# A change to a kernel

A Trainium2 kernel in Tile for eight cores. Each change is traced through the code before it is run; then its result is given, and at the end why.

## The inputs

From the reference program:

~~~python
D_MODEL = 2048
BATCH = 1
SEQ = 128
DEPTH = 2
DEC_BATCH = 1
DEC_SEQ = 512
PAST_LEN = 128
GRID_W = 64
N_HEADS = 16
N_KV_HEADS = 4
HEAD_DIM = 128
GROUP = N_HEADS // N_KV_HEADS
BRANCH = N_HEADS * HEAD_DIM
KV_W = N_KV_HEADS * HEAD_DIM
PROJ_W = 2 * BRANCH + 2 * KV_W
N_MIXERS = 2
N_WINDOW_LAYERS = (DEPTH + 1) // 2
WINDOW = 128
Q_BLOCK = 128
ROPE_THETA = 10000.0
EPS = 1e-6
NEG_INF = -1e30
kernel_name = "hybrid_dit_prefix_window_axial_gqa_step"
_drawn_inputs = setup_float32
def setup_float32(seed: int = 0) -> dict:
    key = jax.random.key(0)
    ks = jax.random.split(key, 14)
    f32 = jnp.float32
    cache_shape = (DEC_BATCH, DEPTH, PAST_LEN, N_KV_HEADS, HEAD_DIM)
    return {
        "x_prompt": jax.random.normal(ks[0], (BATCH, SEQ, D_MODEL), f32),
        "x_sample": jax.random.normal(ks[1], (DEC_BATCH, DEC_SEQ, D_MODEL), f32),
        "c": jax.random.normal(ks[2], (DEC_BATCH, D_MODEL), f32),
        "cache_k": jax.random.normal(ks[3], cache_shape, f32),
        "cache_v": jax.random.normal(ks[4], cache_shape, f32),
        "c_ctx": jax.random.normal(ks[5], (D_MODEL,), f32),
        "norm_g": 1.0 + 0.02 * jax.random.normal(ks[6], (DEPTH, D_MODEL), f32),
        "w_mod": 0.5 * D_MODEL ** -0.5 * jax.random.normal(ks[7], (DEPTH, D_MODEL, 3 * D_MODEL), f32),
        "b_mod": 0.02 * jax.random.normal(ks[8], (DEPTH, 3 * D_MODEL), f32),
        "w_in": D_MODEL ** -0.5 * jax.random.normal(ks[9], (DEPTH, D_MODEL, PROJ_W), f32),
        "q_norm_g": 1.0 + 0.02 * jax.random.normal(ks[10], (DEPTH, HEAD_DIM), f32),
        "k_norm_g": 1.0 + 0.02 * jax.random.normal(ks[11], (DEPTH, HEAD_DIM), f32),
        "sinks": jax.random.normal(ks[12], (N_WINDOW_LAYERS, N_HEADS), f32),
        "w_out": BRANCH ** -0.5 * jax.random.normal(ks[13], (DEPTH, BRANCH, D_MODEL), f32),
    }
def setup_float32(seed=0):
    import zlib
    import numpy as np
    out = dict(_drawn_inputs(seed))
    spreads = {}
    factors = {'cache_k': 5.351,
     'cache_v': 4.281,
     'norm_g': 2.9,
     'q_norm_g': 8.0,
     'k_norm_g': 2.82,
     'sinks': 8.0}
    for name, (base, spread) in spreads.items():
        noise = np.random.default_rng([zlib.crc32(name.encode()), seed]).standard_normal(out[name].shape)
        drawn = base * np.exp(spread * noise) if base else spread * noise
        out[name] = __import__('jax').numpy.asarray(drawn.astype(out[name].dtype))
    for name, factor in factors.items():
        out[name] = (out[name] * factor).astype(out[name].dtype)
    return out
def setup_inputs():
    return {k: jnp.asarray(v).astype(jnp.bfloat16) for k, v in setup_float32(0).items()}
~~~

## The kernel

This version passes the check below.

~~~python
import math
import numpy as np
import ml_dtypes
from concourse import mybir
import concourse.bass as bass
from concourse.libnrt import logical_to_physical_core_id
from concourse.replica_groups import get_dma_mask_from_physical
AF = mybir.ActivationFunctionType
ALU = mybir.AluOpType
AX = mybir.AxisListType
BF = mybir.dt.bfloat16
F32 = mybir.dt.float32
HF = mybir.dt.float16
P = 128
NC8 = 8
KT = 16
NCH = 5
EPS = 1e-6
NEG = -1e30
def input_shard_spec():
    r8 = ("core_a", "core_b", "hbm")
    r4 = ("core_a", "core_b")
    return {
        "x_prompt": (None, None, r8),
        "x_sample": (None, None, r8),
        "norm_g": (None, r8),
        "sinks": (None, r8),
        "cache_k": (None, None, None, r4, None),
        "cache_v": (None, None, None, r4, None),
        "w_out": (None, None, r8),
    }
def _consts():
    row = np.repeat(np.arange(8), 64).astype(np.float32)
    col = np.tile(np.arange(64), 8).astype(np.float32)
    inv = (np.float32(10000.0) ** (-np.arange(32, dtype=np.float32) / np.float32(32))).astype(np.float32)
    rang, cang = row[:, None] * inv, col[:, None] * inv
    t = np.zeros((P, 3, 5, 32), np.float32)
    for b in range(4):
        t[:, 0, b], t[:, 1, b] = np.cos(rang[b * P : (b + 1) * P]), np.sin(rang[b * P : (b + 1) * P])
    t[:, 0, 4], t[:, 1, 4] = np.cos(cang[:P]), np.sin(cang[:P])
    t[:, 2] = -t[:, 1]
    t = t.reshape(P, 480)
    i = np.arange(P)
    ident = np.eye(P, dtype=np.float32)
    prev = np.where(i[None, :] >= i[:, None], 0.0, NEG)
    nxt = np.where(i[None, :] <= i[:, None], 0.0, NEG)
    m = np.concatenate([ident, prev, nxt], axis=1)
    return np.ascontiguousarray(t.astype(np.float32)), np.ascontiguousarray(m.astype(ml_dtypes.bfloat16))
def kernel(tc, ins, outs):
    nc = tc.nc
    pid = nc.sync.partition_id()
    cs_np, m_np = _consts()
    cs_d = nc.inline_tensor(cs_np, name="rope_tab")
    m_d = nc.inline_tensor(m_np, name="mask_tab")
    sel_np = np.zeros((8, P, 4), np.float32)
    sel_np[0::2, :, 0], sel_np[1::2, :, 1], sel_np[0::2, :, 2] = 1.0, 1.0, -0.5
    sel_d = nc.inline_tensor(np.ascontiguousarray(sel_np.reshape(8 * P, 4)), name="sel_tab")
    pid_t = nc.tensor.partition_id()
    slot = (pid_t // 2) * 2
    def after(ins_, *deps):
        for d in deps:
            tc.add_manual_dep(
                ins_.ins, d.ins.name,
                mybir.DependencyInfo(mybir.DependencyClass.Sync, mybir.DependencyReason.DATA),
                reason="load pacing",
            )
    with (
        tc.sbuf_pool(name="const", bufs=1) as cp,
        tc.sbuf_pool(name="wt", bufs=1) as wp,
        tc.sbuf_pool(name="xch", bufs=1) as xp,
        tc.sbuf_pool(name="act", bufs=1) as ap_,
        tc.sbuf_pool(name="wk", bufs=2) as wk,
        tc.psum_pool(name="ps", bufs=1) as pp,
    ):
        h_all = [xp.tile([P, NC8, 2 * P], HF, name=f"hT_{c}") for c in range(NCH)]
        y_all = [xp.tile([P, NC8, 2 * P], HF, name=f"yT_{c}") for c in range(NCH)]
        hT = [h_all, h_all]
        yT = [y_all, y_all]
        ssq0_all = xp.tile([NC8, NCH * P], F32, name="ssq0_all")
        ssq1_all = [xp.tile([NC8, P], F32, name=f"ssq1_all{c}") for c in range(NCH)]
        kv_all = [xp.tile([P, NC8, P], HF, name=f"kv_all{c}") for c in range(NCH)]
        shared = [t[:] for t in h_all + y_all + ssq1_all + kv_all] + [ssq0_all[:]]
        nsem = 1 + 2 * NCH + 2 * NCH + NCH + 2 * NCH + NCH
        with (
            tc.collective(replica_groups=[list(range(8))], shared_outs=shared, sems=nsem) as cc,
            tc.manual_schedule(
                engines={
                    mybir.EngineType.PE, mybir.EngineType.DVE, mybir.EngineType.Activation,
                    mybir.EngineType.Pool, mybir.EngineType.SP,
                }
            ),
        ):
            sem_i = [0]
            def bcast(dst, src, pattern):
                s = cc.sems[sem_i[0]]
                sem_i[0] += 1
                inc = cc.remote_dma_broadcast_einops(dst, src, remote_sem=s, repeat=pattern)
                cc.wait_inc(s, inc, acquire=[dst])
            xtok = ap_.tile([P, NCH, 256], BF, name="xtok")
            nc.sync.dma_start(out=xtok[:, 0, :], in_=ins["x_prompt"][0])
            nc.sync.dma_start(out=xtok[:, 1:5, :], in_=ins["x_sample"][0].rearrange("(b p) c -> p b c", p=P))
            msk = cp.tile([P, 3 * P], BF, name="msk")
            ident, mprev, mnext = msk[:, 0:P], msk[:, P : 2 * P], msk[:, 2 * P : 3 * P]
            nc.scalar.dma_start(out=msk[:], in_=m_d[:, :])
            rows = cp.tile([36, P], BF, name="rows")
            rowsb = cp.tile([12, P], BF, name="rowsb")
            nc.scalar.dma_start(out=rows[0:16, :], in_=ins["c"][0].rearrange("(k p) -> k p", p=P))
            nc.scalar.dma_start(out=rows[16:32, :], in_=ins["c_ctx"].rearrange("(k p) -> k p", p=P))
            nc.scalar.dma_start(out=rows[32:36, :], in_=ins["norm_g"].rearrange("l (h p) -> (l h) p", p=P))
            wm = {}
            wq = [wp.tile([P, KT, 384], BF, name=f"wq{l}") for l in range(2)]
            wz, wo = {}, {}
            hist = []
            def paced(out, in_, depth=3):
                d = nc.sync.dma_start(out=out, in_=in_)
                if len(hist) >= depth:
                    after(d, hist[-depth])
                hist.append(d)
            def load_mod(l, whichs, depth=3):
                src = ins["w_mod"][l].rearrange("(k p) c -> p k c", p=P)
                if 2 in whichs:
                    wm[l, 2] = wp.tile([P, KT, 256], BF, name="wm_g")
                else:
                    wm[l, 0] = wp.tile([P, KT, 512], BF, name="wm_s")
                for w in whichs:
                    for k in range(0, KT, 4):
                        dst = wm[l, 2][:, k : k + 4, :] if w == 2 else wm[l, 0][:, k : k + 4, w * 256 : (w + 1) * 256]
                        paced(dst, src[:, k : k + 4, bass.ds(pid * 256 + w * 2048, 256)], depth)
            def load_wq(l, depths=(), half=None):
                depths = list(depths)
                src = ins["w_in"][l].rearrange("(k p) c -> p k c", p=P)
                for k in range(0, KT, 4):
                    if k == 8 and half is not None:
                        half()
                    r = slice(k, k + 4)
                    paced(wq[l][:, r, 0:256], src[:, r, bass.ds(pid * 256, 256)], depths.pop(0) if depths else 3)
                    paced(
                        wq[l][:, r, 256:384], src[:, r, bass.ds((pid // 2) * 128 + (pid % 2) * 512 + 4096, 128)],
                        depths.pop(0) if depths else 3,
                    )
            def load_wz(l, depth=3):
                src = ins["w_in"][l].rearrange("(k p) c -> p k c", p=P)
                wz[l] = wp.tile([P, KT, 256], BF, name="wz")
                for k in range(0, KT, 4):
                    paced(wz[l][:, k : k + 4, :], src[:, k : k + 4, bass.ds(pid * 256 + 2048, 256)], depth)
            def load_wo(l, depth=3):
                src = ins["w_out"][l].rearrange("(k p) c -> p k c", p=P)
                wo[l] = wp.tile([P, KT, 256], BF, name="wo")
                for k in range(0, KT, 4):
                    paced(wo[l][:, k : k + 4, :], src[:, k : k + 4, :], depth)
            load_mod(0, (0, 1), depth=5)
            for l in range(2):
                nc.sync.dma_start(
                    out=rowsb[6 * l : 6 * l + 6, :],
                    in_=ins["b_mod"][l].rearrange("(w r) -> w r", w=3)[:, bass.ds(pid * 256, 256)].rearrange(
                        "w (h p) -> w h p", p=P
                    ),
                )
            load_wz(0)
            cst = cp.tile([P, 3, 5, 32], F32, name="cst")
            gb = [cp.tile([P, 2, P], BF, name=f"gb{l}") for l in range(2)]
            snk = cp.tile([P, 2], BF, name="snk")
            sel = cp.tile([P, 4], F32, name="sel")
            nc.sync.dma_start(out=sel[:], in_=sel_d[bass.ds(pid * P, P), :])
            kctx = cp.tile([P, 2, P], BF, name="kctx")
            vctx = cp.tile([P, 2, P], BF, name="vctx")
            def load_gain(l):
                nc.sync.dma_start(out=gb[l][:, 0, :], in_=ins["q_norm_g"][l : l + 1, :].broadcast_to([P, P]))
                nc.sync.dma_start(out=gb[l][:, 1, :], in_=ins["k_norm_g"][l : l + 1, :].broadcast_to([P, P]))
            def load_ctx(l):
                nc.sync.dma_start(out=kctx[:, l, :], in_=ins["cache_k"][0, l, :, 0, :])
                nc.sync.dma_start(out=vctx[:, l, :], in_=ins["cache_v"][0, l, :, 0, :])
            load_gain(0)
            nc.sync.dma_start(out=snk[:], in_=ins["sinks"][0:1, :].broadcast_to([P, 2]))
            load_wq(0, (3, 3, 2, 2, 2, 2), half=lambda: nc.sync.dma_start(
                out=cst[:], in_=cs_d[:, :].rearrange("p (a b c) -> p a b c", a=3, b=5)))
            load_ctx(0)
            load_gain(1)
            load_ctx(1)
            nc.scalar.preload_act_table_set("natural_log_exp_and_others")
            eps2 = cp.tile([P, 3], F32, name="eps2")
            nc.vector.memset(eps2[:, 0:1], 2048.0 * EPS)
            nc.vector.memset(eps2[:, 1:2], 128.0 * EPS)
            nc.vector.memset(eps2[:, 2:3], 1.0)
            idh = cp.tile([P, P], HF, name="idh")
            nc.vector.tensor_copy(idh[:], ident)
            ones_b = cp.tile([P, P], BF, name="ones_b")
            nc.vector.memset(ones_b[:], 1.0)
            ones_f = cp.tile([NC8, P], F32, name="ones_f")
            nc.vector.memset(ones_f[:], 1.0)
            def ps(tag="pj", dt=HF):
                if tag == "pj":
                    return pp.tile([P, 512], F32, name="pj", bufs=2)
                if tag == "S":
                    return pp.tile([P, 1024], F32, name="S", bufs=2)
                if tag == "pt":
                    return pp.tile([P, 1024], dt, name="pt", bufs=2)
                if tag == "o":
                    return pp.tile([P, 512], F32, name="pt", bufs=2)
            x0T = ap_.tile([P, 2, NCH * P], BF, name="x0T")
            for g in range(0, 10, 5):
                pt = ps("pt", BF)
                for j in range(5):
                    nc.tensor.transpose(pt[:, j * P : (j + 1) * P], xtok[:, j, (g // 5) * P : (g // 5 + 1) * P], ident)
                nc.vector.tensor_copy(x0T[:, g // 5, :], pt[:, 0 : 5 * P])
            sq0 = ap_.tile([P, 2, NCH * P], BF, name="sq0")
            for h in range(2):
                nc.scalar.activation(sq0[:, h, :], x0T[:, h, :], AF.Square)
            row0 = cp.tile([1, NCH * P], F32, name="row0")
            for a, b in ((0, 512), (512, 640)):
                pr = ps()
                for h in range(2):
                    nc.tensor.matmul(pr[0:1, 0 : b - a], ones_b[:, 0:1], sq0[:, h, a:b], start=h == 0, stop=h == 1)
                nc.vector.tensor_copy(row0[:, a:b], pr[0:1, 0 : b - a])
            bcast(ssq0_all[:], row0[:], "R p f -> S (R p) f")
            pt = ps("pt", BF)
            nc.tensor.transpose(pt[:, 0:36], rows[:], ident[0:36, 0:36])
            vec = cp.tile([P, 48], F32, name="vec")
            nc.vector.tensor_copy(vec[:, 0:36], pt[:, 0:36])
            nc.vector.tensor_scalar(vec[:, 32:36], vec[:, 32:36], math.sqrt(2048.0), None, op0=ALU.mult)
            th_c = cp.tile([P, 32], F32, name="th_c")
            nc.vector.tensor_scalar(th_c[:], vec[:, 0:32], -80.0, None, op0=ALU.max)
            nc.scalar.activation(th_c[:], th_c[:], AF.Exp, scale=-1.0)
            nc.scalar.activation(th_c[:], th_c[:], AF.Ln, bias=eps2[:, 2:3])
            nc.scalar.activation(th_c[:], th_c[:], AF.Exp, scale=-1.0)
            sc = cp.tile([P, KT, 2], HF, name="sc")
            nc.vector.tensor_tensor(
                sc[:].rearrange("p k s -> p s k"), th_c[:].rearrange("p (s k) -> p s k", s=2),
                vec[:, 0:32].rearrange("p (s k) -> p s k", s=2), op=ALU.mult
            )
            def vecb():
                pt = ps("pt", BF)
                nc.tensor.transpose(pt[:, 0:12], rowsb[:], ident[0:12, 0:12])
                nc.vector.tensor_copy(vec[:, 36:48], pt[:, 0:12])
            modv = {}
            def mod_gemv(l, whichs, mid=None):
                pm = ps("o")
                for i, (w, h) in enumerate([(w, h) for w in whichs for h in range(2)]):
                    src = wm[l, 2] if w == 2 else wm[l, 0]
                    off = (0 if w == 2 else w * 256) + h * P
                    if i == 2 and mid is not None:
                        mid()
                    for k in range(KT):
                        nc.tensor.matmul(
                            pm[:, 2 * i : 2 * i + 2], src[:, k, off : off + P], sc[:, k, :], start=k == 0, stop=k == KT - 1
                        )
                n = 2 * len(whichs)
                m = cp.tile([P, n, 2], F32, name=f"mod{l}_{whichs[0]}")
                b0 = 36 + 6 * l + 2 * whichs[0]
                nc.vector.tensor_tensor(
                    m[:], pm[:, 0 : 2 * n].rearrange("p (i s) -> p i s", s=2),
                    vec[:, b0 : b0 + n].unsqueeze(2).broadcast_to([P, n, 2]), op=ALU.add,
                )
                return m
            def mod_ss(l, mid=None):
                m = mod_gemv(l, (0, 1), mid)
                a = cp.tile([P, 2, 2], F32, name=f"a{l}")
                for h in range(2):
                    gv = vec[:, 32 + 2 * l + h : 33 + 2 * l + h]
                    nc.vector.tensor_scalar(a[:, h, :], m[:, 2 + h, :], 1.0, gv, op0=ALU.add, op1=ALU.mult)
                modv[l] = (a, m)
            def mod_gate(l):
                m = mod_gemv(l, (2,))
                return m
            def rs_from(pss, n, name):
                rs = wk.tile([P, n], F32, name=name, bufs=2 if n == P else 1)
                nc.scalar.activation(rs[:], pss, AF.Ln, bias=eps2[:, 0:1])
                nc.scalar.activation(rs[:], rs[:], AF.Exp, scale=-0.5)
                return rs
            def h_own(l, c, xT, rs):
                a, m = modv[l]
                s = 1 if c == 0 else 0
                ho = wk.tile([P, 2, P], HF, name="ho", bufs=3)
                for h in range(2):
                    t = wk.tile([P, P], F32, name="ho_t", bufs=2)
                    nc.vector.scalar_tensor_tensor(t[:], xT[:, h, :], a[:, h, s : s + 1], rs, op0=ALU.mult, op1=ALU.mult)
                    nc.scalar.activation(ho[:, h, :], t[:], AF.Identity, bias=m[:, h, s : s + 1])
                bcast(hT[l][c][:], ho[:].rearrange("p a b -> p (a b)"), "R p f -> S p R f")
            rsb0 = []
            def rsb(a, b):
                pr = ps()
                nc.tensor.matmul(pr[:, 0 : b - a], ones_f[:], ssq0_all[:, a:b], start=True, stop=True)
                rsb0.append(rs_from(pr[:, 0 : b - a], b - a, "rs0" if a else "rs1"))
            def warm(n):
                w = ps("S")
                for i in range(n):
                    nc.tensor.matmul(w[:, 0:512], ident, wm[0, 0][:, i % 4, :], start=True, stop=True)
            warm(5)
            mod_ss(0, mid=lambda: (vecb(), rsb(0, 128)))
            h_own(0, 0, x0T[:, :, 0:P], rsb0[0][:])
            rsb(128, 640)
            warm(6)
            for c in range(1, NCH):
                rs = rsb0[1][:, (c - 1) * P : c * P] if c else rsb0[0][:]
                h_own(0, c, x0T[:, :, c * P : (c + 1) * P], rs)
            pend = [[], []]
            fill = []
            norms = {}
            def flush_norm():
                for key in list(norms):
                    norms.pop(key)()
            def defer(fn):
                pend[1].append(fn)
            def flush():
                pend[0], old = [], pend[0]
                for fn in old:
                    fn()
                pend[0], pend[1] = pend[1], []
            def tables(l):
                eng = nc.vector if l == 0 else nc.gpsimd
                g3 = cp.tile([P, 3, P], F32, name=f"g3_{l}")
                ta = cp.tile([P, 4, 3, P], F32, name="ta")
                tb = cp.tile([P, 4, 3, P], F32, name="tb")
                ops = []
                def gains():
                    eng.tensor_copy(g3[:, 0:2, :], gb[l][:, 0:1, :].broadcast_to([P, 2, P]))
                    eng.tensor_scalar(g3[:, 2, :], gb[l][:, 1, :], math.sqrt(128.0), sel[:, 0:1], op0=ALU.mult, op1=ALU.mult)
                ops.append(gains)
                gv = g3[:].rearrange("p h (a x f) -> p h a x f", a=2, x=2)
                def piece(dst, which, a, x, gx):
                    dv = dst[:].rearrange("p b h (a x f) -> p b h a x f", a=2, x=2)[:, :, :, a, x, :]
                    t = cst[:, which, 0:4, :] if a == 0 else cst[:, which, 4:5, :].broadcast_to([P, 4, 32])
                    t = t.unsqueeze(2).broadcast_to([P, 4, 3, 32])
                    g = gv[:, :, a, gx, :].unsqueeze(1).broadcast_to([P, 4, 3, 32])
                    eng.tensor_tensor(dv, t, g, op=ALU.mult)
                def ident_add(a, x):
                    dv = ta[:].rearrange("p b h (a x f) -> p b h a x f", a=2, x=2)[:, :, 2, a, x, :]
                    eng.tensor_scalar(dv, dv, sel[:, 1:2], None, op0=ALU.add)
                def gains1():
                    eng.tensor_scalar(g3[:, 2, :], g3[:, 2, :], sel[:, 1:2], None, op0=ALU.add)
                for a in range(2):
                    for x in range(2):
                        ops.append(lambda a=a, x=x: piece(ta, 0, a, x, x))
                        ops.append(lambda a=a, x=x: ident_add(a, x))
                        ops.append(lambda a=a, x=x: piece(tb, 2 if x == 0 else 1, a, x, 1 - x))
                ops.append(gains1)
                return g3, ta, tb, ops
            nsink = cp.tile([P, 2], F32, name="nsink")
            sinkf = cp.tile([P, 2], F32, name="sinkf")
            nc.vector.tensor_copy(sinkf[:], snk[:])
            nc.vector.tensor_scalar(nsink[:], snk[:], -1.0, None, op0=ALU.mult)
            def layer_attn_in(l):
                g3, ta, tb = tabs[l]
                st = {}
                st["kT"] = ap_.tile([P, 6, P], HF, name="kT")
                st["qT"] = [ap_.tile([P, 2, P], HF, name=f"qT{c}") for c in range(NCH)]
                st["sz"] = [ap_.tile([P, 2, P], BF, name=f"sz{c}") for c in range(NCH)]
                st["r3"] = [ap_.tile([P, 4], F32, name=f"r3_{c}") for c in range(NCH)]
                st["nr"] = [ap_.tile([P, 2], F32, name=f"nr_{c}") for c in range(NCH)]
                kT = st["kT"]
                last = {}
                def ctx():
                    pt = ps("pt", BF)
                    nc.tensor.transpose(pt[:, 0:P], kctx[:, l, :], ident)
                    nc.vector.tensor_copy(kT[:, 5, :], pt[:, 0:P])
                def pool_m2(c):
                    return l == 1 or c >= 3
                def swap_mult(eng, c):
                    qf = st["qf", c]
                    m2 = st["m2", c] = wk.tile([P, 3, P], F32, name="m2", bufs=2)
                    pv = qf[:].rearrange("p h (a x f) -> p (h a) x f", a=2, x=2)
                    tv = tb[:, c - 1].rearrange("p h (a x f) -> p (h a) x f", a=2, x=2)
                    mv = m2[:].rearrange("p h (a x f) -> p (h a) x f", a=2, x=2)
                    for x in range(2):
                        eng.tensor_tensor(mv[:, :, x, :], pv[:, :, 1 - x, :], tv[:, :, x, :], op=ALU.mult)
                def qkv(c):
                    if l == 1 and c:
                        while fill:
                            fill.pop(0)()
                    pj = ps()
                    st["pj", c] = pj
                    for k in range(KT):
                        last["qkv", c] = nc.tensor.matmul(
                            pj[:, 0:384], hT[l][c][:, k // 2, (k % 2) * P : (k % 2 + 1) * P], wq[l][:, k, :],
                            start=k == 0, stop=k == KT - 1,
                        )
                    qf = wk.tile([P, 3, P], F32, name="qf", bufs=2)
                    st["qf", c] = qf
                    nc.scalar.activation(qf[:].rearrange("p h d -> p (h d)"), pj[:, 0:384], AF.Copy)
                    r3 = st["r3"][c]
                    ss = wk.tile([P, 4], F32, name="ss", bufs=2)
                    junk = wk.tile([P, P], BF, name="junk", bufs=2)
                    for i in (2, 0, 1):
                        nc.scalar.activation(junk[:], qf[:, i, :], AF.Square, accum_out=ss[:, i : i + 1])
                    nc.scalar.activation(ss[:, 0:3], ss[:, 0:3], AF.Ln, bias=eps2[:, 1:2])
                    nc.scalar.activation(r3[:, 2:3], ss[:, 2:3], AF.Exp, scale=sel[:, 2:3])
                    nc.scalar.activation(r3[:, 0:2], ss[:, 0:2], AF.Exp, scale=-0.5)
                    if c and pool_m2(c):
                        swap_mult(nc.gpsimd, c)
                def post(c):
                    while fill:
                        fill.pop(0)()
                    qf = st["qf", c]
                    r3 = st["r3"][c]
                    qk = wk.tile([P, 3, P], HF, name="qk", bufs=3)
                    st["qk", c] = qk
                    if c == 0:
                        nc.vector.tensor_tensor(qk[:, 0:2, :], qf[:, 0:2, :], g3[:, 0:2, :], op=ALU.mult)
                        nc.vector.scalar_tensor_tensor(
                            qk[:, 2, :], qf[:, 2, :], r3[:, 2:3], g3[:, 2, :], op0=ALU.mult, op1=ALU.mult
                        )
                    else:
                        b = c - 1
                        if not pool_m2(c):
                            swap_mult(nc.vector, c)
                        m2 = st["m2", c]
                        m1 = wk.tile([P, 3, P], F32, name="m1", bufs=1)
                        nc.vector.tensor_tensor(m1[:], qf[:], ta[:, b], op=ALU.mult)
                        nc.vector.tensor_tensor(m1[:, 2, :], m1[:, 2, :], m2[:, 2, :], op=ALU.add)
                        nc.vector.tensor_scalar(qk[:, 2, :], m1[:, 2, :], r3[:, 2:3], None, op0=ALU.mult)
                        nc.vector.tensor_tensor(qk[:, 0:2, :], m1[:, 0:2, :], m2[:, 0:2, :], op=ALU.add)
                    bcast(kv_all[c][:], qk[:, 2, :], "R p f -> S p R f")
                    nc.vector.tensor_scalar(st["nr"][c][:], r3[:, 0:2], -1.0, None, op0=ALU.mult)
                def kvout():
                    kvb = wk.tile([P, NC8, P], BF, name="kvb", bufs=1)
                    nc.vector.tensor_copy(kvb[:], kv_all[0][:])
                    for i in range(2):
                        nc.sync.dma_start(
                            out=outs[2 + i][0, l],
                            in_=kvb[:].rearrange("p (j two) f -> p j two f", two=2)[:, :, i, :],
                        )
                def tr(c):
                    qk = st["qk", c]
                    pt = ps("pt")
                    for i in range(2):
                        nc.tensor.transpose(pt[:, i * P : (i + 1) * P], qk[:, i, :], idh[:])
                    nc.vector.tensor_copy(st["qT"][c][:].rearrange("p h t -> p (h t)"), pt[:, 0:256])
                def trk(c):
                    pt = ps("pt")
                    nc.tensor.transpose(pt[:, 0:P], kv_all[c][:, bass.ds(slot, 1), :].rearrange("p a b -> p (a b)"), idh[:])
                    nc.vector.tensor_copy(kT[:, c, :], pt[:, 0:P])
                def zproj(c):
                    pj = ps()
                    for h in range(2):
                        for k in range(KT):
                            last["z", c] = nc.tensor.matmul(
                                pj[:, h * P : (h + 1) * P], wz[l][:, k, h * P : (h + 1) * P],
                                hT[l][c][:, k // 2, (k % 2) * P : (k % 2 + 1) * P],
                                start=k == 0, stop=k == KT - 1,
                            )
                    th = wk.tile([P, 2, 256], F32, name="th", bufs=2)
                    nc.vector.tensor_scalar(th[:, 0, :], pj[:, 0:256], -80.0, None, op0=ALU.max)
                    nc.scalar.activation(th[:, 1, :], th[:, 0, :], AF.Exp, scale=-1.0)
                    nc.scalar.activation(th[:, 1, :], th[:, 1, :], AF.Ln, bias=eps2[:, 2:3])
                    nc.scalar.activation(th[:, 1, :], th[:, 1, :], AF.Exp, scale=-1.0)
                    defer(lambda: nc.gpsimd.tensor_tensor(
                        st["sz"][c][:].rearrange("p h t -> p (h t)"), th[:, 1, :], th[:, 0, :], op=ALU.mult
                    ))
                def keys(c):
                    if c == 0:
                        return [0], {}
                    if l == 0:
                        lo, hi = max(1, c - 1), min(4, c + 1)
                        masks = {}
                        if c - 1 >= 1:
                            masks[c - 1] = mprev
                        if c + 1 <= 4:
                            masks[c + 1] = mnext
                        return list(range(lo, hi + 1)) + [5], masks
                    return [1, 2, 3, 4, 5], {}
                def smax2(c):
                    slots, masks = keys(c)
                    n = len(slots) * P
                    S = ps("S")[:].rearrange("p (h k) -> p h k", h=2)
                    for h in range(2):
                        q = st["qT"][c][:, h, :]
                        j = 0
                        while j < len(slots):
                            s0 = slots[j]
                            if s0 in masks:
                                nc.tensor.matmul(S[:, h, j * P : (j + 1) * P], q, kT[:, s0, :], start=True, stop=False)
                                nc.tensor.matmul(S[:, h, j * P : (j + 1) * P], ident, masks[s0], start=False, stop=True)
                                j += 1
                                continue
                            e = j
                            while e < len(slots) and slots[e] == s0 + (e - j) and slots[e] not in masks:
                                e += 1
                            nc.tensor.matmul(
                                S[:, h, j * P : e * P], q, kT[:, s0 : s0 + e - j, :].rearrange("p a b -> p (a b)"),
                                start=True, stop=True,
                            )
                            j = e
                    rm = wk.tile([P, 10], F32, name="rm", bufs=6)
                    nc.vector.reduce_max(rm[:, 0:2], S[:, :, 0:n], axis=AX.X)
                    nc.vector.tensor_tensor(rm[:, 2:4], rm[:, 0:2], st["nr"][c][:], op=ALU.mult)
                    nc.vector.tensor_tensor(rm[:, 2:4], rm[:, 2:4], nsink[:], op=ALU.min)
                    nc.vector.tensor_tensor(rm[:, 6:8], rm[:, 2:4], sinkf[:], op=ALU.add)
                    st["S", c] = S, rm
                    flush_norm()
                def exps(c):
                    n = len(keys(c)[0]) * P
                    S, rm = st["S", c]
                    Pm = wk.tile([P, 2, 4 * P], HF, name="Pm", bufs=4)
                    for h in range(2):
                        nc.scalar.activation(
                            Pm[:, h, 0:n], S[:, h, 0:n], AF.Exp, bias=rm[:, 2 + h : 3 + h],
                            scale=st["r3"][c][:, h : h + 1], accum_out=rm[:, 4 + h : 5 + h],
                        )
                    nc.scalar.activation(rm[:, 8:10], rm[:, 6:8], AF.Exp)
                    st["Pm", c] = Pm
                    def norm():
                        nc.vector.tensor_tensor(rm[:, 4:6], rm[:, 4:6], rm[:, 8:10], op=ALU.add)
                        nc.vector.reciprocal(rm[:, 8:10], rm[:, 4:6])
                        for h in range(2):
                            nc.vector.tensor_scalar(Pm[:, h, 0:n], Pm[:, h, 0:n], rm[:, 8 + h : 9 + h], None, op0=ALU.mult)
                    norms[l, c] = norm
                def ptr2(c):
                    slots, _ = keys(c)
                    n = len(slots)
                    PT = st["PT", c] = wk.tile([P, 5, 2, P], HF, name="PT", bufs=2)
                    Pm = st["Pm", c]
                    if (l, c) in norms:
                        flush_norm()
                    pt = ps("pt")
                    for h in range(2):
                        for j in range(n):
                            nc.tensor.transpose(pt[:, (2 * j + h) * P : (2 * j + h + 1) * P], Pm[:, h, j * P : (j + 1) * P], idh[:])
                    nc.scalar.activation(
                        PT[:, 0:n].rearrange("p j h q -> p (j h q)"), pt[:, 0 : 2 * n * P], AF.Copy
                    )
                def smax(c, h):
                    slots, masks = keys(c)
                    n = len(slots) * P
                    S = ps("S")
                    S = S[:, 0:n]
                    q = st["qT"][c][:, h, :]
                    j = 0
                    while j < len(slots):
                        s0 = slots[j]
                        if s0 in masks:
                            nc.tensor.matmul(S[:, j * P : (j + 1) * P], q, kT[:, s0, :], start=True, stop=False)
                            nc.tensor.matmul(S[:, j * P : (j + 1) * P], ident, masks[s0], start=False, stop=True)
                            j += 1
                            continue
                        e = j
                        while e < len(slots) and slots[e] == s0 + (e - j) and slots[e] not in masks and (e // 4) == (j // 4):
                            e += 1
                        nc.tensor.matmul(
                            S[:, j * P : e * P], q, kT[:, s0 : s0 + e - j, :].rearrange("p a b -> p (a b)"),
                            start=True, stop=True,
                        )
                        j = e
                    rm = wk.tile([P, 4], F32, name="rm", bufs=6)
                    nc.vector.reduce_max(rm[:, 0:1], S, axis=AX.X)
                    if l == 0:
                        nc.vector.tensor_scalar(
                            rm[:, 1:2], rm[:, 0:1], st["nr"][c][:, h : h + 1], nsink[:, h : h + 1], op0=ALU.mult, op1=ALU.min
                        )
                    else:
                        nc.vector.tensor_scalar(rm[:, 1:2], rm[:, 0:1], st["nr"][c][:, h : h + 1], None, op0=ALU.mult)
                    Pm = wk.tile([P, 2, 4 * P], HF, name="Pm", bufs=4)[:].rearrange("p a b -> p (a b)")
                    nc.scalar.activation(
                        Pm[:, 0:n], S, AF.Exp, bias=rm[:, 1:2], scale=st["r3"][c][:, h : h + 1], accum_out=rm[:, 2:3]
                    )
                    if l == 0:
                        nc.scalar.activation(rm[:, 3:4], sinkf[:, h : h + 1], AF.Exp, bias=rm[:, 1:2])
                    st["Pm", c, h] = Pm
                    def norm():
                        if l == 0:
                            nc.vector.tensor_tensor(rm[:, 2:3], rm[:, 2:3], rm[:, 3:4], op=ALU.add)
                        nc.vector.reciprocal(rm[:, 3:4], rm[:, 2:3])
                        nc.vector.tensor_scalar(Pm[:, 0:n], Pm[:, 0:n], rm[:, 3:4], None, op0=ALU.mult)
                    flush_norm()
                    norms[l, c, h] = norm
                def ptr(c, h):
                    slots, _ = keys(c)
                    n = len(slots) * P
                    if h == 0:
                        st["PT", c] = wk.tile([P, 5, 2, P], HF, name="PT", bufs=2)
                    PT, Pm = st["PT", c], st["Pm", c, h]
                    if (l, c, h) in norms:
                        flush_norm()
                    pt = ps("pt")
                    for j in range(len(slots)):
                        nc.tensor.transpose(pt[:, j * P : (j + 1) * P], Pm[:, j * P : (j + 1) * P], idh[:])
                    src = pt[:, 0:n].rearrange("p (j q) -> p j q", q=P)
                    if h == 0 and l == 0 and c > 0:
                        nc.vector.tensor_copy(PT[:, 0 : len(slots), h, :], src)
                    else:
                        nc.scalar.activation(PT[:, 0 : len(slots), h, :], src, AF.Copy)
                def pv(c):
                    slots, _ = keys(c)
                    PT = st["PT", c]
                    o = ps("o")
                    for j, s0 in enumerate(slots):
                        vv = vctx[:, l, :] if s0 == 5 else kv_all[s0][:, bass.ds(slot + 1, 1), :].rearrange("p a b -> p (a b)")
                        nc.tensor.matmul(
                            o[:, 0:256], vv, PT[:, j].rearrange("p h q -> p (h q)"), start=j == 0, stop=j == len(slots) - 1
                        )
                    yo = wk.tile([P, 256], HF, name="yo", bufs=3)
                    nc.vector.tensor_tensor(yo[:], o[:, 0:256], st["sz"][c][:].rearrange("p h t -> p (h t)"), op=ALU.mult)
                    bcast(yT[l][c][:], yo[:], "R p f -> S p R f")
                return {"q": qkv, "t": tr, "z": zproj, "e": None if l else exps, "s": smax if l else smax2, "x": ptr if l else ptr2, "v": pv, "k": kvout, "p": post, "u": trk, "h": ctx}
            tabs = {}
            def mk_tables(l):
                g3, ta, tb, tops = tables(l)
                tabs[l] = (g3, ta, tb)
                fill.extend(tops)
            mk_tables(0)
            lay = {0: layer_attn_in(0)}
            gates = {}
            gateb = []
            x1T = ap_.tile([P, 2, NCH * P], F32, name="x1T")
            x1b = ap_.tile([P, 2, NCH * P], HF, name="sq0")
            o0 = {}
            def O0(c):
                s = 1 if c == 0 else 0
                pj = ps()
                for o in range(2):
                    for k in range(KT):
                        o0["last", c] = nc.tensor.matmul(
                            pj[:, o * P : (o + 1) * P], wo[0][:, k, o * P : (o + 1) * P],
                            yT[0][c][:, k // 2, (k % 2) * P : (k % 2 + 1) * P], start=k == 0, stop=k == KT - 1,
                        )
                cs = slice(c * P, (c + 1) * P)
                for o in range(2):
                    nc.vector.scalar_tensor_tensor(
                        x1T[:, o, cs], pj[:, o * P : (o + 1) * P], gates[0][:, o, s : s + 1], x0T[:, o, cs], op0=ALU.mult, op1=ALU.add
                    )
                sq = wk.tile([P, 2, P], BF, name="sq1", bufs=2)
                nc.scalar.activation(sq[:], x1T[:, :, cs], AF.Square)
                defer(lambda: nc.scalar.activation(x1b[:, :, cs], x1T[:, :, cs], AF.Copy))
                o0["sq", c] = sq
            def R0(c):
                pr = ps("o")
                sq = o0["sq", c]
                for o in range(2):
                    nc.tensor.matmul(pr[0:1, 0:P], ones_b[:, 0:1], sq[:, o, :], start=o == 0, stop=o == 1)
                row = wk.tile([1, P], F32, name="row1", bufs=2)
                nc.vector.tensor_copy(row[:], pr[0:1, 0:P])
                bcast(ssq1_all[c][:], row[:], "R p f -> S (R p) f")
            def B0(c):
                pr2 = ps("o")
                nc.tensor.matmul(pr2[:, 0:P], ones_f[:], ssq1_all[c][:], start=True, stop=True)
                rs = rs_from(pr2[:, 0:P], P, "rs1")
                h_own(1, c, x1T[:, :, c * P : (c + 1) * P], rs[:])
            dgs = []
            def gateD():
                for s in range(2):
                    for h in range(2):
                        dg = wk.tile([P, P], HF, name="dg", bufs=4)
                        nc.vector.tensor_scalar(dg[:], ident, gates[1][:, h, s : s + 1], None, op0=ALU.mult)
                        dgs.append(dg)
            def gateB():
                for s in range(2):
                    pg = ps("o")
                    for h in range(2):
                        nc.tensor.matmul(pg[:, h * P : (h + 1) * P], ones_b[:], dgs[2 * s + h][:], start=True, stop=True)
                    gt = cp.tile([P, 256], F32, name=f"gateb{s}")
                    nc.vector.tensor_copy(gt[:], pg[:, 0:256])
                    gateb.append(gt)
            x1tok = {}
            def X1(c):
                if not x1tok:
                    x1tok[0] = ap_.tile([P, NCH, 256], HF, name="xtok")
                pt = ps("pt")
                for h in range(2):
                    nc.tensor.transpose(pt[:, h * P : (h + 1) * P], x1b[:, h, c * P : (c + 1) * P], idh[:])
                nc.vector.tensor_copy(x1tok[0][:, c, :], pt[:, 0:256])
            oos = {}
            def O1(c):
                s = 1 if c == 0 else 0
                pj = ps()
                for k in range(KT):
                    nc.tensor.matmul(
                        pj[:, 0:256], yT[1][c][:, k // 2, (k % 2) * P : (k % 2 + 1) * P], wo[1][:, k, :],
                        start=k == 0, stop=k == KT - 1,
                    )
                t = wk.tile([P, 256], F32, name="ot", bufs=1)
                nc.vector.tensor_tensor(t[:], pj[:, 0:256], gateb[s][:], op=ALU.mult)
                oo = wk.tile([P, 256], BF, name="oo", bufs=5)
                nc.vector.tensor_tensor(oo[:], t[:], x1tok[0][:, c, :], op=ALU.add)
                oos[c] = oo
            def J1(*chunks):
                sm = {}
                for c in chunks:
                    sm[c] = cc.sems[sem_i[0]]
                    sem_i[0] += 1
                for arm in tc.SwitchCoreId([mybir.EngineType.Pool, mybir.EngineType.SP]):
                    rank = arm.logical % 8
                    base = arm.logical - rank
                    node = arm.node_id_4
                    phys = [logical_to_physical_core_id(base + r, node) for r in range(8)]
                    masks = [get_dma_mask_from_physical(p, phys[0]) for p in phys]
                    for c in chunks:
                        cc.remote_dma(
                            h_all[c][:, rank, :].bitcast(BF), oos[c][:], remote_sem=sm[c],
                            pid=phys[0] % 8, routing_id=arm.pa.rid, dma_engine_mask=masks[rank],
                        )
                    if rank == 0:
                        for c in chunks:
                            cc.wait_inc(sm[c], sum(bin(m).count("1") for m in masks), acquire=[h_all[c][:]])
                            dst = outs[0][0] if c == 0 else outs[1][0, (c - 1) * P : c * P, :]
                            nc.sync.dma_start(out=dst, in_=h_all[c][:].bitcast(BF).rearrange("p r f -> p (r f)"))
            def gate(l):
                gates[l] = mod_gate(l)
            glob = {
                "o": O0, "r": R0, "b": B0, "O": O1, "J": J1, "f": flush_norm, "m": lambda: mod_ss(1), "g": gate, "j": lambda: mk_tables(1), "Y": gateD, "W": gateB, "I": X1,
                "A": lambda: load_mod(0, (2,)), "B": lambda: load_wo(0), "C": lambda: load_mod(1, (0, 1), 2),
                "D": lambda: load_wq(1, (2,) * 8), "E": lambda: load_wz(1, 2), "F": lambda: load_mod(1, (2,), 2), "G": lambda: load_wo(1, 2),
            }
            def run(text):
                for tok in text.split():
                    f, a = tok[0], [int(x) for x in tok[1:]]
                    first = f in "qQzZoOpP"
                    if first:
                        flush()
                        if f not in "oOpz":
                            flush_norm()
                    if f in glob:
                        glob[f](*a)
                    elif f == "N":
                        lay[1] = layer_attn_in(1)
                    elif f.islower():
                        lay[0][f](*a)
                    else:
                        lay[1][f.lower()](*a)
                    if f in "ABCDEFG":
                        continue
                    if not first:
                        flush()
                    if f in "zogm" or 1 in tabs:
                        for _ in range(1 if 1 in tabs else 0):
                            if fill:
                                fill.pop(0)()
            run("z0 z1 z2 q0 p0 q1 p1 A B C t0 q2 h p2 D q3 u0 t1 s0 e0 p3 q4 z3 u1 u2 t2 s1 e1 t3 u3 x0 z4 f p4 v0 s2 x1 e2 g0 E F u4 t4 s3 e3 v1 j x2 m")
            run("s4 e4 v2 f o0 x3 x4 r0 v3 o1 v4 b0 o2 r1 k o3 r2 b1 N Q0 r3 b2 o4 P0 G Q1 H r4 b3 P1 T0 Z0 b4")
            run("Q2 U0 P2 T1 Q3 U1 S00 S01 P3 T2 Q4 U2 X00 g1 P4 Z1 X01 T3 Y Z2 I0 V0 U3 W T4 K I1 Z3 I2 U4 S10 I3 S11 I4 Z4 S20 X10 S21 X11 O0 J0")
            run("S30 X20 V1 S31 X21 S40 X30 V2 S41 X31 f O1 X40 V3 J1 X41 O2 V4 J2 O3 J3 O4 J4")
~~~

## The check

Each version is built for the chip and then run in the instruction-level simulator with its race detector on. The run must end, and the outputs must be finite and agree with the reference within bounds. A version can fail by a data race, a semaphore race, a deadlock, NaN or inf, wrong values, a read of memory that it has not written, or a refusal by the build. The simulator fills memory that was never written with NaN and refuses most reads of bytes that still belong to an earlier tile. Tile gives a tile its slot at its first write; tiles of one tag take their slots in the order in which the code first writes them, while other ready work may be reordered; a deadlock over slots is found when the kernel is built.

## Change 1, to the kernel above

~~~diff
--- before.py
+++ after.py
@@ -705,7 +705,7 @@
                     first = f in "qQzZoOpP"
                     if first:
                         flush()
-                        if f not in "oOpz":
+                        if f not in "oOpzPZ":
                             flush_norm()
                     if f in glob:
                         glob[f](*a)
@@ -723,7 +723,7 @@
                         for _ in range(1 if 1 in tabs else 0):
                             if fill:
                                 fill.pop(0)()
-            run("z0 z1 z2 q0 p0 q1 p1 A B C t0 q2 h p2 D q3 u0 t1 s0 e0 p3 q4 z3 u1 u2 t2 s1 e1 t3 u3 x0 z4 f p4 v0 s2 x1 e2 g0 E F u4 t4 s3 e3 v1 j x2 m")
-            run("s4 e4 v2 f o0 x3 x4 r0 v3 o1 v4 b0 o2 r1 k o3 r2 b1 N Q0 r3 b2 o4 P0 G Q1 H r4 b3 P1 T0 Z0 b4")
-            run("Q2 U0 P2 T1 Q3 U1 S00 S01 P3 T2 Q4 U2 X00 g1 P4 Z1 X01 T3 Y Z2 I0 V0 U3 W T4 K I1 Z3 I2 U4 S10 I3 S11 I4 Z4 S20 X10 S21 X11 O0 J0")
-            run("S30 X20 V1 S31 X21 S40 X30 V2 S41 X31 f O1 X40 V3 J1 X41 O2 V4 J2 O3 J3 O4 J4")
+            run("z0 z1 z2 z3 z4 q0 p0 q1 p1 A B C t0 q2 h p2 D q3 u0 t1 s0 e0 p3 q4 u1 u2 t2 s1 e1 t3 u3 x0 p4 f v0 j s2 x1 e2 g0 E F u4 t4 s3 e3 v1 m")
+            run("s4 x2 e4 v2 f x3 o0 x4 k v3 r0 v4 o1 b0 o2 r1 o3 r2 b1 N o4 r3 b2 Q0 r4 P0 b3 Q1 H G P1 T0 b4 Z0")
+            run("Q2 U0 P2 T1 Q3 U1 S00 S01 P3 T2 Q4 U2 X00 P4 X01 T3 V0 U3 Z1 g1 T4 U4")
+            run("S10 Y S11 Z2 S20 X10 I0 S21 X11 W V1 Z3 S30 X20 I1 S31 X21 V2 Z4 K S40 X30 O0 I2 S41 X31 V3 f X40 J0 I3 X41 O1 V4 I4 J1 O2 J2 O3 J3 O4 J4")
~~~

### Trace

1. Hunks in order.
 - `"oOpz"` becomes `"oOpzPZ"`: P and Z no longer call `flush_norm()`; touches `rm`, `Pm`.
 - Layer-0 text: z3, z4 move ahead of q0 (`th`, `sz`, `pj`); j moves to after v0 (`ta`, `tb`); x2 goes between s4 and e4; k moves ahead of b0; x3, x4, v3, v4 shift.
 - Crossover: o4 now precedes Q0; G follows H.
 - Layer-1 text: V0 precedes Z1; g1, Y, W, I, Z2..Z4, K, O0 and J0 are spread among the S/X tokens. No shape, semaphore or pool changes.

2. Are norms lost? At most one is pending: `smax` calls `flush_norm()` before `norms[l, c, h] = norm`, and `smax2` flushes before `exps` adds one. S01's norm survives P3 and is flushed at Q4, before X00 and X01. S11's survives Z2 and is flushed in S20, before X11. S31's is flushed in S40, S41's by f before X40. Layer 0: norm0 at q4, norm1 at f, norm2 in s3, norm3 in s4, norm4 at f after v2; all precede their x. Closed also by `if (l, c, h) in norms: flush_norm()`.

3. Does five z in a row starve `th` (bufs=2)? A deferred `sz` product runs at the second flush. z2's flush issues sz0 before the third `th`; z3 issues sz1, z4 sz2, q0 sz3, p0 sz4. No slot waits for a later read. Layer 1: Z0 is issued at U0, Z1 at T4, Z2 at X10, Z3 at X20, Z4 at S40. Each precedes its V, so `st["sz"][c]` is written before `yo` reads it.

4. Does j overwrite live tables? `ta` and `tb` have bufs=1. Layer 0's last reader is p4, which comes before `f v0 j`. The 14 ops in `fill` drain one per token and are forced by `while fill` in post. N, needing `tabs[1]`, comes later.

5. Slots. S: s2 follows e0, s3 follows e1, s4 follows e2. `PT` (bufs=2): x2 needs v0, x3 needs v1, x4 needs v2, all earlier; X20 needs V0, X30 needs V1, X40 needs V2, all earlier. `Pm` (bufs=4): e4 needs x0; S20 needs X00, S21 X01, S30 X10, S31 X11, S40 X20, S41 X21; all earlier. `sq1`: o2 after r0, o3 after r1, o4 after r2. `qk` (bufs=3): P3 after T0, P4 after T1. `dg` has four buffers for four tiles. Every wait points backwards in the text.

6. Weights with one slot: E (wz) follows z4; F (wm_g) follows g0; G (wo) follows o4; C (wm_s) follows mod_ss(0). m follows C, g1 follows F, O0 follows G. SP waits only for earlier work.

7. Producers before readers. s1 needs u1, u2, h; s2 needs u3; s3 needs u4: all earlier. S10 needs kT 1..5: U1..U4 and H precede it. Y follows g1; W follows Y and precedes O0. I0 precedes O0, I1 precedes O1, I2 O2, I3 O3, I4 O4.

8. Can a peer overwrite a shared buffer still being read?
 - `h_all[c]` by b_c: the sender needs `ssq1_all[c]` from all cores; each core's r_c matmul follows its z_c and q_c on TensorE, whose matmuls complete in program order per the Trainium skill's TensorE page.
 - `kv_all[c]` by P_c: Q_c needs every core's b_c. u and v readers precede that core's b_c matmul. For c=0 the copy in k is on VectorE ahead of b0's `scalar_tensor_tensor`, so k's move gives a direct chain.
 - `y_all[c]` by V_c: V0 needs every core's P0, after its Q0; all o tokens now precede Q0.
 - `h_all[c]` by J_c: O_c needs rank 0's V_c, whose `yo` reads `sz` from Z_c, with Q_c earlier on TensorE.

9. Does J0 before V4 hang? Rank 0 waits inside the switch for all J0 sends. Those need O0, hence V0 from every core, issued before J0. No peer needs rank 0's V4 to reach its own J0. Semaphores: 1+5+5+5+5+5+5+5+5 = 41, equal to `nsem` = 1+10+10+5+10+5 = 41; each is used once.

10. Weighing: no slot, read-before-write or cross-core order breaks. The riskiest access is rank 0's `h_all[0]` being overwritten by J0 while later chunks still run; `bcast(yT[l][c][:], yo[:], ...)`, fed by `sz` of the same chunk, closes it. The engine that issues each broadcast is not shown, but the order is identical on all cores. A pass is forecast.

Verdict before the run: it passes the check (chance of passing: 88 in 100).

### Result

The version passed the check.

## Why change 1 passed

A near version failed with a data race:

~~~text
concourse.bass_interp.WorkerRaceCondition: Worker process crashed during simulation: 1 (exit code 1), 2 (exit code 1), 3 (exit code 1), 4 (exit code 1), 5 (exit code 1), 6 (exit code 1), 7 (exit code 1), 8 (exit code 1)
Worker 1 raised bass_rust.RaceCondition: Multi-core race on kv_all0_132: prior op issued by core 0, current op issued by core 4 (detected on core 0)
WRITE(kv_all0_132) without proper synchronization with prior op READ(kv_all0_132) which is core 0 DVE instruction #158, but this WRITE is only synchronized with core 0 DVE instructions through #150.
[cut]
~~~

From that version to this one:

~~~diff
--- before.py
+++ after.py
@@ -725,5 +725,5 @@
                                 fill.pop(0)()
             run("z0 z1 z2 z3 z4 q0 p0 q1 p1 A B C t0 q2 h p2 D q3 u0 t1 s0 e0 p3 q4 u1 u2 t2 s1 e1 t3 u3 x0 p4 f v0 j s2 x1 e2 g0 E F u4 t4 s3 e3 v1 m")
-            run("s4 x2 e4 v2 f x3 o0 x4 v3 r0 v4 o1 b0 o2 r1 o3 r2 b1 N o4 r3 b2 Q0 k r4 P0 b3 Q1 H G P1 T0 b4 Z0")
+            run("s4 x2 e4 v2 f x3 o0 x4 k v3 r0 v4 o1 b0 o2 r1 o3 r2 b1 N o4 r3 b2 Q0 r4 P0 b3 Q1 H G P1 T0 b4 Z0")
             run("Q2 U0 P2 T1 Q3 U1 S00 S01 P3 T2 Q4 U2 X00 P4 X01 T3 V0 U3 Z1 g1 T4 U4")
             run("S10 Y S11 Z2 S20 X10 I0 S21 X11 W V1 Z3 S30 X20 I1 S31 X21 V2 Z4 K S40 X30 O0 I2 S41 X31 V3 f X40 J0 I3 X41 O1 V4 I4 J1 O2 J2 O3 J3 O4 J4")
~~~

The change could most easily have broken at `kvout`. On VectorE, `nc.vector.tensor_copy(kvb[:], kv_all[0][:])` reads a buffer that every peer's P0 broadcast rewrites. The token order `x4 k v3 r0` keeps it right: k's read precedes r0's row copy on VectorE, a strict FIFO by the Trainium skill. Every core's b0 needs that row in `ssq1_all[0]`, Q0 needs every b0, and P0 follows Q0.

The near version had `b2 Q0 k r4 P0`. There the latest-issued of core 0's broadcasts that a peer consumes before P0 is r2's, through b2; Q0 consumes b0's, which was issued earlier. r4 feeds only b4, and r3 only b3, both after P0. So nothing core 0 sends after k is awaited by core 4's write. The message names the read #158 and synchronisation through #150. After r2's copy come b1 (2), o4 (2), r3 (1), b2 (2), then k. That is eight VectorE instructions, which likely makes r2's copy #150 and k #158.

In the kernel before the change, k stood after b0 but before r2 (`r1 k o3 r2 b1 N Q0 r3 b2 o4 P0`), so r2 and b2 protected it.

The rule, from the message: a remote write must be ordered after the owner's read.

On a chip. No chip run of this version is shown, and a pass in the simulator leaves that open.

The trace in hindsight. The forecast was right, and step 8 decided it: "the copy in k is on VectorE ahead of b0's" `scalar_tensor_tensor`, so k's move closes the pair the near version raced on. Recounted: 14 fill ops, 41 semaphores, the deferred `sz` products, the norm flushes and the `S`, `PT` and `Pm` slot reuses all agree. Step 10 named `h_all[0]` under J0 as the riskiest access, while the printed failure lay at `kv_all[0]`. Step 10 left the issuing engine open. Step 9's wait is held by the SP `dma_start` that reads the acquired `h_all[c]`, since `cc.wait_inc` executes nothing. The pass settles the remaining doubts for the simulator only.

To carry over. When a token that reads a shared exchange buffer is moved, find the latest-issued broadcast of the reader's core that the overwriting peer consumes before its write, and check that the reader's core issues it after the read, from a source that depends on work behind the read on the reading engine, as r0's row copy follows k's read on VectorE.
